# A change to a kernel

A Trainium2 kernel in Tile for eight cores. Each change is traced through the code before it is run; then its result is given, and at the end why.

## The inputs

From the reference program:

~~~python
D_MODEL = 1024
BATCH = 1
SEQ = 512
DEPTH = 2
N_MEM = 256
HEAD_DIM = 64
MIX_WIDTH = D_MODEL
MEM_HEADS = 4
MEM_WIDTH = MEM_HEADS * HEAD_DIM
MAIN_WIDTH = MIX_WIDTH - MEM_WIDTH
SB_HEADS = MAIN_WIDTH // HEAD_DIM
CONV_WIDTH = 3
D_FF = -(-8 * D_MODEL // (3 * 256)) * 256
N_A_LAYERS = DEPTH // 2
N_B_LAYERS = DEPTH - N_A_LAYERS
BLOCK_Q = 128
EPS = 1e-6
kernel_name = "shortconv_stickbreaking_yoco_hybrid"
_drawn_inputs = setup_float32
def setup_float32(seed: int = 0) -> dict:
    key = jax.random.key(0)
    ks = jax.random.split(key, 16)
    f32 = jnp.float32
    def nrm(k, shape, fan_in):
        return jax.random.normal(k, shape, f32) * (fan_in ** -0.5)
    def gain(k, shape):
        return jnp.ones(shape, f32) + 0.02 * jax.random.normal(k, shape, f32)
    x = jax.random.normal(ks[0], (BATCH, SEQ, D_MODEL), f32)
    mem = jax.random.normal(ks[1], (BATCH, N_MEM, D_MODEL), f32)
    return {
        "x": x,
        "mem": mem,
        "mix_norm": gain(ks[2], (DEPTH, D_MODEL)),
        "a_in": nrm(ks[3], (N_A_LAYERS, D_MODEL, 3 * MAIN_WIDTH + MEM_WIDTH), D_MODEL),
        "conv_w": nrm(ks[4], (N_A_LAYERS, CONV_WIDTH, MAIN_WIDTH), CONV_WIDTH),
        "b_in": nrm(ks[5], (N_B_LAYERS, D_MODEL, MAIN_WIDTH + MEM_WIDTH), D_MODEL),
        "kv_norm": gain(ks[6], (D_MODEL,)),
        "w_kv_shared": nrm(ks[7], (D_MODEL, 2 * MAIN_WIDTH), D_MODEL),
        "w_mem_kv": nrm(ks[8], (DEPTH, D_MODEL, 2 * MEM_WIDTH), D_MODEL),
        "w_o": nrm(ks[9], (DEPTH, MIX_WIDTH, D_MODEL), MIX_WIDTH),
        "ffn_norm": gain(ks[10], (DEPTH, D_MODEL)),
        "w_gate": nrm(ks[11], (DEPTH, D_MODEL, D_FF), D_MODEL),
        "w_up": nrm(ks[12], (DEPTH, D_MODEL, D_FF), D_MODEL),
        "w_down": nrm(ks[13], (DEPTH, D_FF, D_MODEL), D_FF),
        "mem_norm": gain(ks[14], (D_MODEL,)),
        "final_norm": gain(ks[15], (D_MODEL,)),
    }
def setup_float32(seed=0):
    import zlib
    import numpy as np
    out = dict(_drawn_inputs(seed))
    spreads = {}
    factors = {'kv_norm': 19.279, 'ffn_norm': 3.429, 'mem_norm': 8.0, 'final_norm': 8.218}
    for name, (base, spread) in spreads.items():
        noise = np.random.default_rng([zlib.crc32(name.encode()), seed]).standard_normal(out[name].shape)
        drawn = base * np.exp(spread * noise) if base else spread * noise
        out[name] = __import__('jax').numpy.asarray(drawn.astype(out[name].dtype))
    for name, factor in factors.items():
        out[name] = (out[name] * factor).astype(out[name].dtype)
    return out
def setup_inputs():
    return {k: jnp.asarray(v).astype(jnp.bfloat16) for k, v in setup_float32(0).items()}
~~~

## The kernel

This version passes the check below.

~~~python
import numpy as np
import ml_dtypes
import concourse.bass as bass
from concourse import mybir
F32 = mybir.dt.float32
BF = mybir.dt.bfloat16
HF = mybir.dt.float16
ACT = mybir.ActivationFunctionType
ALU = mybir.AluOpType
AX = mybir.AxisListType
CORES = ("core_a", "core_b", "hbm")
EPS = 1e-6
NSEM = 37
FW = (128, 128, 96)
def input_shard_spec():
    return {
        "x": (None, None, CORES),
        "mem": (None, None, CORES),
        "mix_norm": (None, CORES),
        "kv_norm": (CORES,),
        "ffn_norm": (None, CORES),
        "mem_norm": (CORES,),
        "final_norm": (CORES,),
        "w_o": (None, None, CORES),
        "w_gate": (None, None, CORES),
        "w_up": (None, None, CORES),
        "w_down": (None, None, CORES),
    }
def _consts():
    w = np.zeros((8, 128, 640), np.float32)
    s = np.arange(128)
    for c in range(8):
        par = c % 2
        w[c, :, 0:128] = np.eye(128)
        w[c, :, 128:256] = -(s[:, None] > s[None, :]).astype(np.float32)
        w[c, :, 256:384] = -1.0
        w[c, :, 384:512] = np.where(s[:, None] >= s[None, :], -1e9, 0.0)
        w[c, :, 512:576] = np.where(s[:, None] >= 2 * np.arange(64)[None, :] + par, -1e9, 0.0)
        w[c, :, 576] = 1.0 - par
        w[c, :, 577] = par
        w[c, :, 578:600] = 1.0
    return w.astype(ml_dtypes.bfloat16)
def kview(ap):
    return ap.rearrange("(k p) f -> p k f", p=128)
def kernel(tc, ins, outs):
    nc = tc.nc
    E = mybir.EngineType
    pid = nc.sync.partition_id()
    pidP = nc.tensor.partition_id()
    pidA = nc.scalar.partition_id()
    table = nc.inline_tensor(_consts(), name="ctable")
    with tc.sbuf_pool(name="sb", bufs=1) as sb, tc.psum_pool(name="ps", bufs=1) as pp:
        with tc.manual_schedule(engines={E.PE, E.DVE, E.Activation, E.Pool, E.SP}):
            _body(tc, ins, outs[0], sb, pp, table, pid, pidP, pidA)
def _body(tc, ins, out, sb, pp, table, pid, pidP, pidA):
    nc = tc.nc
    parP = pidP % 2
    PE, DVE, SCA, POOL, SP = nc.tensor, nc.vector, nc.scalar, nc.gpsimd, nc.sync
    mul, add, sub, mx_, mn_ = ALU.mult, ALU.add, ALU.subtract, ALU.max, ALU.min
    def S(shape, dt, name, bufs=1, tag=None):
        return sb.tile(shape, dt, name=name, tag=tag or name, bufs=bufs)
    def P(name, dt=F32, n=512):
        return pp.tile([128, n], dt, name=name, tag="mm", bufs=8)
    def H(h):
        return slice(h * 256, h * 256 + 256)
    def after(inst, dep):
        tc.add_manual_dep(inst.ins, dep.ins.name,
                          mybir.DependencyInfo(mybir.DependencyClass.Sync, mybir.DependencyReason.DATA),
                          reason="load order")
    zer = S([128, 512], BF, "zer")
    DVE.memset(zer[:], 0.0)
    def warm(n, name):
        ps = P("warm_" + name)
        for _ in range(n):
            PE.matmul(ps[:], lhsT=zer[:, 0:128], rhs=zer[:], start=True, stop=True)
    xs = S([128, 4, 128], BF, "xs")
    ms = S([128, 2, 128], BF, "ms")
    ident = S([128, 128], BF, "ident")
    cst = S([128, 448], BF, "cst")
    gr1 = S([3, 128], BF, "gr1")
    gr2 = S([6, 128], BF, "gr2")
    Gb = S([128, 128], BF, "Gb")
    DVE.memset(gr2[:], 0.0)
    onesb = S([128, 1], BF, "onesb")
    DVE.memset(onesb[:], 1.0)
    tab = table[bass.ds(pid, 1)].rearrange("a p f -> (a p) f")
    SCA.dma_start(out=ident[:], in_=table[0, :, 0:128])
    SP.dma_start(out=xs[:], in_=ins["x"][0].rearrange("(j p) d -> p j d", p=128))
    SCA.dma_start(out=gr1[0:2, :], in_=ins["mix_norm"][:, :])
    SCA.dma_start(out=gr1[2:3, :], in_=ins["mem_norm"][:].unsqueeze(0))
    SCA.dma_start(out=gr2[3:6, 0:96], in_=ins["conv_w"][0, :, bass.ds(pidA * 96, 96)])
    SCA.dma_start(out=gr2[1:3, :], in_=ins["ffn_norm"][:, :])
    SCA.dma_start(out=gr2[0:1, :], in_=ins["kv_norm"][:].unsqueeze(0))
    parb = S([128, 2], BF, "parb")
    SCA.dma_start(out=parb[:], in_=table[bass.ds(pidA, 1), :, 576:578].rearrange("a p f -> (a p) f"))
    half_pid = pid // 2
    a_in = kview(ins["a_in"][0])
    wqm0 = S([128, 8, 64], BF, "wqm0")
    wmk = S([128, 8, 2, 64], BF, "wmk")
    wmv = S([128, 8, 2, 64], BF, "wmv")
    wa = [S([128, 8, 96], BF, f"wa{i}") for i in range(3)]
    def load_wa(i):
        return SP.dma_start(out=wa[i][:], in_=a_in[:, :, bass.ds(pid * 96 + 768 * i, 96)])
    def load_wmk(l):
        return SP.dma_start(out=wmk[:, :, l, :], in_=kview(ins["w_mem_kv"][l])[:, :, bass.ds(half_pid * 64, 64)])
    def load_wmv(l):
        return SP.dma_start(out=wmv[:, :, l, :], in_=kview(ins["w_mem_kv"][l])[:, :, bass.ds(half_pid * 64 + 256, 64)])
    load_wa(1)
    SP.dma_start(out=ms[:], in_=ins["mem"][0].rearrange("(j p) d -> p j d", p=128))
    SP.dma_start(out=wqm0[:], in_=a_in[:, :, bass.ds(half_pid * 64 + 2304, 64)])
    wom = [S([64, 4, 128], BF, f"wom{l}") for l in range(2)]
    wo_main0 = S([96, 8, 128], BF, "wo_main0")
    wo1 = S([128, 8, 128], BF, "wo1")
    wg, wu, wd = [], [], []
    def alloc_ffn(l):
        wg.append(S([128, 8, 352], BF, f"wg{l}", tag="wg"))
        wu.append(S([128, 8, 352], BF, f"wu{l}", tag="wu"))
        wd.append((S([128, 8, 2, 128], BF, f"wd{l}_a", tag="wda"), S([96, 8, 128], BF, f"wd{l}_b", tag="wdb")))
    def load_gu(l, kh):
        ks = slice(kh * 4, kh * 4 + 4)
        return (SP.dma_start(out=wg[l][:, ks], in_=kview(ins["w_gate"][l])[:, ks]),
                SP.dma_start(out=wu[l][:, ks], in_=kview(ins["w_up"][l])[:, ks]))
    def load_down(l):
        wdr = ins["w_down"][l].rearrange("(r f) d -> f r d", r=8)
        return [SP.dma_start(out=wd[l][0][:], in_=wdr[0:256].rearrange("(p j) r d -> p r j d", j=2)),
                SP.dma_start(out=wd[l][1][:], in_=wdr[256:352])]
    def ffcols(j):
        return slice(j, 256, 2) if j < 2 else slice(256, 352)
    b_in = kview(ins["b_in"][0])
    wkv = kview(ins["w_kv_shared"][:, :])
    wq = S([128, 8, 192], BF, "wq")
    wk = S([128, 8, 128], BF, "wk")
    wv = S([128, 8, 128], BF, "wv")
    hf = pid * 64 + half_pid * 64
    hs = half_pid * 192 + 128
    xg0t = S([128, 2, 8, 256], HF, "xg0")
    xg0 = [xg0t[:, h] for h in range(2)]
    gg = S([128, 8, 2], F32, "gg")
    mg = S([128, 8, 256], HF, "mg")
    ss0 = S([128, 8, 6], F32, "ss0")
    ym = [S([64, 8, 128], HF, f"ym{h}") for h in range(2)]
    yc = [S([96, 8, 256], HF, f"yc{h}") for h in range(2)]
    xf = [S([128, 8, 256], HF, f"xf{h}") for h in range(2)]
    ssf = [[S([128, 8, 2], F32, f"ssf{l}_{h}") for h in range(2)] for l in range(2)]
    hid = [[S([FW[j], 8, 256], HF, f"hid_{j}{h}") for h in range(2)] for j in range(3)]
    x2gt = S([128, 2, 8, 256], HF, "x2gt")
    x2g = [x2gt[:, h] for h in range(2)]
    ss2 = [S([128, 8, 2], F32, f"ss2{h}") for h in range(2)]
    yat = [S([128, 8, 256], HF, f"yat{h}") for h in range(2)]
    og = [xg0[0], S([128, 8, 128], HF, "og1"), S([128, 8, 128], HF, "og2")]
    sso = [S([128, 8, 2], F32, "sso0"), S([128, 8, 1], F32, "sso1"), S([128, 8, 1], F32, "sso2")]
    shared = [*xg0, gg, mg, ss0, *ym, *yc, *xf, *ssf[0], *ssf[1], *hid[0], *hid[1], *hid[2], *x2g, *ss2, *yat, *sso, *og[1:]]
    def full(t):
        return t if isinstance(t, bass.AP) else t[:]
    hx = S([128, 8], F32, "nhalf")
    POOL.memset(hx[:], -0.5)
    q1 = S([128, 512], HF, "q1")
    with tc.collective(replica_groups=[list(range(8))], shared_outs=[full(t) for t in shared], sems=NSEM) as cc:
        used = [0]
        open_ = {}
        def gather(dst, src, group=None, last=False):
            if group in open_:
                sem, n0, dsts = open_[group]
            else:
                sem, n0, dsts = cc.sems[used[0]], 0, []
                used[0] += 1
            dst = full(dst)
            n0 += cc.remote_dma_broadcast_einops(dst, src, remote_sem=sem, repeat="R p f -> S p R f")
            dsts = dsts + [dst]
            if group is None or last:
                cc.wait_inc(sem, n0, acquire=dsts)
                open_.pop(group, None)
            else:
                open_[group] = (sem, n0, dsts)
        def sumsq(dst, src, tag):
            sq = S([128, 512], BF, "sq_" + tag, bufs=2, tag="sq")
            SCA.activation(sq[:, 0:256], src, ACT.Square)
            def rest():
                ps = P("ssp_" + tag)
                for j in range(2):
                    PE.matmul(ps[:, j:j + 1], lhsT=sq[:, j * 128:(j + 1) * 128], rhs=one, start=True, stop=True)
                sl_ = S([128, 2], F32, "ssl" + tag)
                p = DVE.tensor_copy(sl_[:], ps[:, 0:2])
                gather(dst, sl_[:])
                return p
            return rest
        def mean_sq(gss, n, tag):
            t = S([128, 8], F32, "rs_" + tag, bufs=2, tag="rs")
            DVE.reduce_sum(t[:, 0:n], gss.rearrange("p r n -> p n r"), axis=AX.X)
            t2 = S([128, 8], F32, "rs2_" + tag, bufs=2, tag="rs2")
            DVE.tensor_scalar(t2[:, 0:n], t[:, 0:n], 1.0 / 1024.0, EPS, op0=mul, op1=add)
            return t2
        def rstd(dst, gss, n, tag, dst32=None):
            t2 = mean_sq(gss, n, tag)
            POOL.tensor_tensor(dst, t2[:, 0:n], hx[:, 0:n], op=ALU.pow)
            if dst32 is not None:
                POOL.tensor_tensor(dst32, t2[:, 0:n], hx[:, 0:n], op=ALU.pow)
        def bcast_ps(r, n, tag):
            ps = P("bc_" + tag)
            for j in range(n):
                PE.matmul(ps[:, j * 128:(j + 1) * 128], lhsT=r[:, j:j + 1].to_broadcast([128, 128]),
                          rhs=identh[:], start=True, stop=True)
            return ps
        def bcast(dst, r, n, tag, dve=False):
            ps = bcast_ps(r, n, tag)
            if dve:
                DVE.tensor_copy(dst, ps[:, 0:n * 128])
            else:
                SCA.activation(dst, ps[:, 0:n * 128], ACT.Copy)
        SCA.preload_act_table_set("exp_and_others")
        warm(7, "a")
        gc1p = P("gc1p", BF, 1024)
        PE.transpose(gc1p[:, 0:3], gr1[:], ident[0:3, 0:3])
        xps = [P(f"xps{h}", BF, 1024) for h in range(2)]
        for j in range(4):
            PE.transpose(xps[j // 2][:, (j % 2) * 128:(j % 2 + 1) * 128], xs[:, j, :], ident[:])
        gc1 = S([128, 3], F32, "gc1")
        DVE.tensor_copy(gc1[:], gc1p[:, 0:3])
        xT_g = S([128, 512], HF, "xT_g")
        negT, neg1, maskF, maskS = cst[:, 0:128], cst[:, 128:256], cst[:, 256:384], cst[:, 384:448]
        one = onesb[:]
        p = DVE.tensor_scalar(xT_g[:, H(0)], xps[0][:, 0:256], gc1[:, 0:1], None, op0=mul)
        gather(xg0[0], xT_g[:, H(0)])
        after(load_wa(2), p)
        load_wa(0)
        load_wmk(0)
        warm(2, "a2")
        sq0 = S([128, 512], BF, "sq_x", bufs=2, tag="sq")
        for h in range(2):
            SCA.activation(sq0[:, H(h)], xps[h][:, 0:256], ACT.Square)
        mps = P("mps", BF, 1024)
        for j in range(2):
            PE.transpose(mps[:, j * 128:(j + 1) * 128], ms[:, j, :], ident[:])
        mT_g = S([128, 256], HF, "mT_g")
        DVE.tensor_scalar(mT_g[:], mps[:, 0:256], gc1[:, 2:3], None, op0=mul)
        sqm = S([128, 512], BF, "sq_m", bufs=2, tag="sq")
        SCA.activation(sqm[:, 0:256], mps[:, 0:256], ACT.Square)
        warm(5, "a3")
        ssp = P("ssp0")
        for j in range(6):
            src = sq0[:, j * 128:(j + 1) * 128] if j < 4 else sqm[:, (j - 4) * 128:(j - 3) * 128]
            PE.matmul(ssp[:, j:j + 1], lhsT=src, rhs=one, start=True, stop=True)
        ssl0 = S([128, 6], F32, "ssl0")
        p = DVE.tensor_copy(ssl0[:], ssp[:, 0:6])
        gather(ss0, ssl0[:])
        gather(mg, mT_g[:])
        p = DVE.tensor_scalar(xT_g[:, H(1)], xps[1][:, 0:256], gc1[:, 0:1], None, op0=mul)
        gather(xg0[1], xT_g[:, H(1)])
        after(load_wmv(0), p)
        SP.dma_start(out=cst[:, 0:448], in_=tab[:, 128:576])
        SP.dma_start(out=wo_main0[:], in_=ins["w_o"][0, 0:768, :].rearrange("(r p) d -> p r d", p=96))
        SP.dma_start(out=wom[0][:], in_=ins["w_o"][0, 768:1024, :].rearrange("(h p) d -> p h d", p=64))
        load_wmk(1)
        alloc_ffn(0)
        xT = S([128, 512], F32, "xT", bufs=2, tag="xres")
        for h in range(2):
            DVE.tensor_copy(xT[:, H(h)], xps[h][:, 0:256])
        identh = S([128, 128], HF, "identh")
        DVE.tensor_copy(identh[:], ident[:])
        par = S([128, 2], F32, "par")
        DVE.tensor_copy(par[:], parb[:])
        par8 = S([128, 2], F32, "par8")
        DVE.tensor_scalar(par8[:], par[:], 0.125, None, op0=mul)
        gc2 = S([128, 6], F32, "gc2")
        g_ffn = [gc2[:, 1:2], gc2[:, 2:3]]
        dg = S([96, 3, 96], HF, "dg")
        xTgf = S([128, 512], F32, "xTgf", tag="xgf")
        cu = S([96, 514], HF, "cu")
        DVE.memset(cu[:, 0:2], 0.0)
        def second_gains():
            ps = P("gc2p", BF, 1024)
            PE.transpose(ps[:, 0:6], gr2[:], ident[0:6, 0:6])
            DVE.tensor_copy(gc2[:], ps[:, 0:6])
            ggl = S([128, 2], F32, "ggl")
            DVE.tensor_copy(ggl[:, 0:1], gc1[:, 1:2])
            DVE.tensor_copy(ggl[:, 1:2], gc2[:, 0:1])
            gather(gg, ggl[:])
        class MemAttn:
            def __init__(s, l):
                s.l, s.st = l, [{}, {}]
            def q(s, i, w, xt):
                ps = s.st[i]["qps"] = P(f"qm{s.l}{i}")
                for k in range(8):
                    PE.matmul(ps[0:64, 0:128], lhsT=w(k), rhs=xt[:, i, k, bass.ds(parP * 128, 128)], start=k == 0, stop=k == 7)
            def select(s, i, r, dve=False):
                n = f"{s.l}{i}"
                q = s.st[i]["q"] = S([64, 128], HF, "qsel" + n, tag=f"qsel{i}")
                if dve:
                    DVE.tensor_copy(q[:], s.st[i]["qps"][0:64, 0:128])
                else:
                    SCA.activation(q[:], s.st[i]["qps"][0:64, 0:128], ACT.Copy)
                t = S([128, 1], F32, "sct" + n)
                sc = s.st[i]["sc"] = S([128, 1], F32, "sc" + n)
                DVE.tensor_scalar(t[:], r[:, 2 * i:2 * i + 1], par8[:, 0:1], None, op0=mul)
                DVE.scalar_tensor_tensor(sc[:], r[:, 2 * i + 1:2 * i + 2], par8[:, 1:2], t[:], op0=mul, op1=add)
            def scores(s, i, kT):
                n = f"{s.l}{i}"
                sp = s.st[i]["s"] = P("msc" + n)
                PE.matmul(sp[:, 0:256], lhsT=s.st[i]["q"][:], rhs=kT[:], start=True, stop=True)
                mx = S([128, 1], F32, "mx" + n)
                DVE.reduce_max(mx[:], sp[:, 0:256], axis=AX.X)
                nb = s.st[i]["nb"] = S([128, 1], F32, "nb" + n)
                DVE.scalar_tensor_tensor(nb[:], mx[:], -1.0, s.st[i]["sc"][:], op0=mul, op1=mul)
            def exps(s, i):
                n = f"{s.l}{i}"
                pe = s.st[i]["pe"] = S([128, 256], F32, "pe" + n, tag=f"pe{i}")
                sm = s.st[i]["sm"] = S([128, 1], F32, "sm" + n)
                SCA.activation(pe[:], s.st[i]["s"][:, 0:256], ACT.Exp, bias=s.st[i]["nb"][:], scale=s.st[i]["sc"][:], accum_out=sm[:])
            def norm(s, i):
                n = f"{s.l}{i}"
                rc = S([128, 1], F32, "rc" + n)
                DVE.reciprocal(rc[:], s.st[i]["sm"][:])
                pn = s.st[i]["pn"] = S([128, 256], HF, "pn" + n, tag=f"pn{i}")
                DVE.tensor_scalar(pn[:], s.st[i]["pe"][:], rc[:], None, op0=mul)
            def transp(s, i, act=False):
                n = f"{s.l}{i}"
                pt = P("pt" + n, HF, 1024)
                for kt in range(2):
                    PE.transpose(pt[:, kt * 128:(kt + 1) * 128], s.st[i]["pn"][:, kt * 128:(kt + 1) * 128], identh[:])
                pT = s.st[i]["pT"] = S([128, 256], HF, "pT" + n, tag=f"pT{i}")
                if act:
                    SCA.activation(pT[:], pt[:, 0:256], ACT.Copy)
                else:
                    DVE.tensor_copy(pT[:], pt[:, 0:256])
            def out(s, i, v, act=False):
                n = f"{s.l}{i}"
                yo = P("yo" + n)
                for kt in range(2):
                    PE.matmul(yo[0:64, 0:128], lhsT=v[:, kt, s.l * 64:(s.l + 1) * 64], rhs=s.st[i]["pT"][:, kt * 128:(kt + 1) * 128],
                              start=kt == 0, stop=kt == 1)
                ys = S([64, 128], HF, "yms" + n, tag=f"yms{i}")
                p = SCA.activation(ys[:], yo[0:64, 0:128], ACT.Copy) if act else DVE.tensor_copy(ys[:], yo[0:64, 0:128])
                gather(ym[i], ys[:])
                return p
        def proj(w, M, rhs, ps, h):
            for k in range(8):
                PE.matmul(ps[0:M, 0:256], lhsT=w(k), rhs=rhs[h][:, k, :], start=k == 0, stop=k == 7)
        def mem_k(l):
            ps = P(f"mk{l}")
            for k in range(8):
                PE.matmul(ps[0:64, 0:256], lhsT=wmk[:, k, l, :], rhs=mg[:, k, :], start=k == 0, stop=k == 7)
            t = S([64, 256], HF, f"kTm{l}")
            DVE.tensor_tensor(t[:], ps[0:64, 0:256], rBm[0:64, :], op=mul)
            return t
        vm = S([128, 2, 128], HF, "vm")
        def mem_v(l):
            ps = P(f"mv{l}")
            for i in range(2):
                for k in range(8):
                    PE.matmul(ps[:, i * 64:(i + 1) * 64], lhsT=mg[:, k, i * 128:(i + 1) * 128], rhs=wmv[:, k, l, :],
                              start=k == 0, stop=k == 7)
            for i in range(2):
                SCA.activation(vm[:, i, l * 64:(l + 1) * 64], ps[:, i * 64:(i + 1) * 64], ACT.Copy, scale=r0[:, 4 + i:5 + i])
        r0 = S([128, 6], F32, "r0")
        r0h = S([128, 6], HF, "r0h")
        rr = S([128, 4], F32, "rr")
        rrh = S([128, 4], BF, "rrh")
        rrl = S([128, 4], BF, "rrl")
        def norms0():
            t2 = mean_sq(ss0[:], 6, "0")
            for c in (0, 4, 2):
                POOL.tensor_tensor(r0h[:, c:c + 2], t2[:, c:c + 2], hx[:, 0:2], op=ALU.pow)
            DVE.reciprocal(rr[:], t2[:, 0:4])
            DVE.tensor_copy(rrh[:], rr[:])
            DVE.tensor_tensor(rrl[:], rr[:], rrh[:], op=sub)
        rBm = S([128, 256], F32, "rBm")
        y0 = S([96, 512], HF, "y0")
        m0 = MemAttn(0)
        class Conv:
            def __init__(s, h):
                s.h = h
            def c(s):
                s.cps = P(f"cps{s.h}")
                proj(lambda k: wa[1][:, k, :], 96, xg0, s.cps, s.h)
                s.c_ = S([96, 256], F32, f"c{s.h}", bufs=2, tag="c_")
                SCA.activation(s.c_[:], s.cps[0:96, 0:256], ACT.Copy)
            def u(s):
                ps = P(f"ups{s.h}")
                proj(lambda k: wa[2][:, k, :], 96, xg0, ps, s.h)
                s.cur = S([96, 256], F32, f"cur{s.h}", bufs=2, tag="cur")
                DVE.tensor_tensor(s.cur[:], ps[0:96, 0:256], s.c_[:], op=mul)
            def b(s):
                ps = P(f"bps{s.h}")
                proj(lambda k: wa[0][:, k, :], 96, xg0, ps, s.h)
                s.b_ = S([96, 256], F32, f"b{s.h}", bufs=2, tag="b_")
                SCA.activation(s.b_[:], ps[0:96, 0:256], ACT.Copy)
            def norms(s):
                s.bc = [P(f"bc0{s.h}"), None]
                for j in range(2):
                    c = 2 * s.h + j
                    for t, r in enumerate((rrh, rrl)):
                        PE.matmul(s.bc[0][:, j * 128:(j + 1) * 128], lhsT=r[:, c:c + 1].to_broadcast([128, 128]),
                                  rhs=ident[:], start=t == 0, stop=t == 1)
                s.bc[1] = bcast_ps(r0h[:, 2 * s.h:2 * s.h + 2], 2, f"1{s.h}")
                DVE.tensor_tensor(cu[:, 2 + s.h * 256:258 + s.h * 256], s.bc[0][0:96, 0:256], s.cur[:], op=mul)
                s.br = S([96, 256], F32, f"br{s.h}", bufs=2, tag="br")
                DVE.tensor_tensor(s.br[:], s.bc[1][0:96, 0:256], s.b_[:], op=mul)
            def conv(s):
                ps = P(f"conv{s.h}")
                for i in range(3):
                    PE.matmul(ps[0:96, 0:256], lhsT=dg[:, i, :], rhs=cu[:, s.h * 256 + i:s.h * 256 + i + 256],
                              start=i == 0, stop=i == 2)
                p = DVE.tensor_tensor(y0[:, H(s.h)], ps[0:96, 0:256], s.br[:], op=mul)
                gather(yc[s.h], y0[:, H(s.h)])
                return p
        c0, c1 = Conv(0), Conv(1)
        qw0 = lambda k: wqm0[:, k, :]
        warm(2, "b")
        c0.c()
        m0.q(0, qw0, xg0t)
        second_gains()
        for i in range(3):
            DVE.tensor_scalar(dg[:, i, :], ident[0:96, 0:96], gc2[0:96, 3 + i:4 + i], None, op0=mul)
        norms0()
        c0.u()
        c0.b()
        c0.norms()
        bcast(rBm[:], r0h[:, 4:6], 2, "m")
        DVE.tensor_copy(r0[:], r0h[:])
        kT0 = mem_k(0)
        m0.select(0, r0)
        p = c0.conv()
        after(load_gu(0, 0)[0], p)
        load_wmv(1)
        m0.scores(0, kT0)
        m0.exps(0)
        c1.c()
        m0.norm(0)
        mem_v(0)
        c1.u()
        m0.transp(0)
        m0.q(1, qw0, xg0t)
        p = m0.out(0, vm)
        after(load_gu(0, 1)[0], p)
        m0.select(1, r0)
        c1.b()
        m0.scores(1, kT0)
        m0.exps(1)
        DVE.tensor_scalar(xTgf[:], xT[:], g_ffn[0], None, op0=mul)
        def send_x(dst, dst_ss, acc, res_g, res, gcol, h, l, x_new, then=None):
            pay = S([128, 256], HF, f"pay{l}{h}", bufs=2, tag="pay")
            p = DVE.scalar_tensor_tensor(pay[:], acc, gcol, res_g[:, H(h)], op0=mul, op1=add)
            gather(dst[h], pay[:])
            if then:
                then()
            DVE.tensor_tensor(x_new[:, H(h)], acc, res[:, H(h)], op=add)
            return p, sumsq(dst_ss[h], x_new[:, H(h)], f"f{l}{h}")
        x1 = S([128, 512], F32, "x1", bufs=2, tag="xres")
        def wo0(h):
            acc = P(f"wo0{h}")
            for r in range(8):
                PE.matmul(acc[:, 0:256], lhsT=wo_main0[:, r, :], rhs=yc[h][:, r, :], start=r == 0, stop=False)
            for m in range(4):
                PE.matmul(acc[:, 0:256], lhsT=wom[0][:, m, :], rhs=ym[h][:, 2 * m:2 * m + 2, :], start=False, stop=m == 3)
            return send_x(xf, ssf[0], acc[:, 0:256], xTgf, xT, g_ffn[0], h, 0, x1)
        p, sum00 = wo0(0)
        c1.norms()
        c1.conv()
        m0.norm(1)
        kTm1 = mem_k(1)
        m0.transp(1)
        sum00()
        mem_v(1)
        p = m0.out(1, vm)
        a = SP.dma_start(out=wk[:, :, 0:64], in_=wkv[:, :, bass.ds(hs, 64)])
        after(a, p)
        SP.dma_start(out=wk[:, :, 64:128], in_=wkv[:, :, bass.ds(hf, 64)])
        load_down(0)
        SP.dma_start(out=Gb[:], in_=ins["final_norm"][:].unsqueeze(0).to_broadcast([128, 128]))
        SCA.preload_act_table_set("silu_and_others")
        def ffn(l, mid, hooks, between, finish, pieces):
            rB = S([128, 512], F32, f"rBf{l}", bufs=2, tag="rB")
            hl = [S([FW[j], 512], HF, f"hl{l}_{j}", tag=f"hl{j}") for j in range(3)]
            def evac(gu, j, h):
                M = FW[j]
                gs = S([128, 256], HF, f"gs{l}{j}{h}", bufs=2, tag="gs")
                DVE.tensor_tensor(gs[0:M], gu[0:M, 0:256], rB[0:M, H(h)], op=mul)
                sg = S([128, 256], HF, f"sg{l}{j}{h}", bufs=2, tag="sg")
                SCA.activation(sg[0:M], gs[0:M], ACT.Silu)
                us = S([128, 256], HF, f"us{l}{j}{h}", bufs=2, tag="us")
                DVE.tensor_tensor(us[0:M], gu[0:M, 256:512], rB[0:M, H(h)], op=mul)
                p = DVE.tensor_tensor(hl[j][:, H(h)], us[0:M], sg[0:M], op=mul)
                if h == 0 or (l == 1 and j < 2):
                    gather(hid[j][h], hl[j][:, H(h)], f"hid{l}{h}", j == 2 - h)
                else:
                    gather(hid[j][h], hl[j][:, H(h)])
                if j == 2 and h == 0:
                    rstd(rrs[1][:], ssf[l][1][:], 2, f"f{l}1")
                hooks(j, h, p)
            last_sum = None
            rrs = [S([128, 2], HF, f"rf{l}{h}") for h in range(2)]
            wait = None
            for n in range(6):
                h, j = n // 3, n % 3
                M = FW[j]
                gu = P(f"gu{l}{j}{h}")
                for w, o in ((wg[l], 0), (wu[l], 256)):
                    for k in range(8):
                        PE.matmul(gu[0:M, o:o + 256], lhsT=w[:, k, ffcols(j)], rhs=xf[h][:, k, :],
                                  start=k == 0, stop=k == 7)
                    if n == 1 and o == 0 and l == 1:
                        last_sum = mid()
                    if j == 1 and o == 0:
                        bcast(rB[:, H(h)], rrs[h], 2, f"f{l}{h}")
                        if h or l:
                            evac(*wait)
                if n == 0:
                    rstd(rrs[0][:], ssf[l][0][:], 2, f"f{l}0")
                    if l == 0:
                        last_sum = mid()
                if n == 1:
                    last_sum()
                    if l == 0:
                        evac(*wait)
                if j:
                    evac(gu, j, h)
                wait = (gu, j, h)
            for n, (h, c0_, c1_) in enumerate(pieces):
                if l == 1:
                    dps = []
                    for t0 in range(c0_, c1_, 128):
                        dp = P(f"dn1{n}{t0}")
                        t = h * 256 + t0
                        PE.matmul(dp[:, 0:128], lhsT=x3h[:, t:t + 128], rhs=identh[:], start=True, stop=False)
                        for j in range(3):
                            for r in range(8):
                                PE.matmul(dp[:, 0:128], lhsT=hid[j][h][:, r, t0:t0 + 128],
                                          rhs=wd[l][0][:, r, j, :] if j < 2 else wd[l][1][:, r, :],
                                          start=False, stop=(j == 2 and r == 7))
                        dps.append(dp)
                    finish(n, dps)
                    continue
                dp = P(f"dn{l}{n}")
                for j in range(3):
                    for r in range(8):
                        PE.matmul(dp[:, 0:c1_ - c0_], lhsT=wd[l][0][:, r, j, :] if j < 2 else wd[l][1][:, r, :],
                                  rhs=hid[j][h][:, r, c0_:c1_], start=(j == 0 and r == 0), stop=(j == 2 and r == 7))
                        if n == 1 and j == 1 and r == 3:
                            between()
                finish(n, dp)
        wqh = S([128, 8, 192], HF, "wqh")
        wkh = S([128, 8, 128], HF, "wkh")
        wvh = S([128, 8, 128], HF, "wvh")
        gq8 = S([128, 8], F32, "gq8")
        DVE.tensor_scalar(gq8[:], gg[:, :, 0], 0.125, None, op0=mul)
        def scale_w(dst, src, c, g):
            for k in range(8):
                if k < 4:
                    DVE.tensor_scalar(dst[:, k, c], src[:, k, c], g(k), None, op0=mul)
                else:
                    SCA.activation(dst[:, k, c], src[:, k, c], ACT.Copy, scale=g(k))
        gkv = lambda k: gg[:, k, 1:2]
        gm = lambda k: gg[:, k, 0:1]
        def hooks0(j, h, p):
            if (j, h) == (0, 0):
                a = SP.dma_start(out=wv[:, :, 0:64], in_=wkv[:, :, bass.ds(hf + 768, 64)])
                after(a, p)
                SP.dma_start(out=wv[:, :, 64:128], in_=wkv[:, :, bass.ds(hs + 768, 64)])
            elif (j, h) == (2, 0):
                a = SP.dma_start(out=wq[:, :, 128:192], in_=b_in[:, :, bass.ds(half_pid * 64 + 768, 64)])
                after(a, p)
                scale_w(wqh, wq, slice(0, 128), lambda k: gq8[:, k:k + 1])
            elif (j, h) == (1, 0):
                scale_w(wkh, wk, slice(0, 128), gkv)
            elif (j, h) == (1, 1):
                scale_w(wvh, wv, slice(0, 128), gkv)
            elif (j, h) == (2, 1):
                scale_w(wqh, wq, slice(128, 192), gm)
        r2 = S([128, 4], F32, "r2")
        r2h = S([128, 4], HF, "r2h")
        x2 = S([128, 512], F32, "x2", bufs=2, tag="xres")
        sums2 = []
        x2gf = S([128, 512], F32, "x2gf", tag="xgf2")
        def finish0(h, dp):
            if h == 1:
                rstd(r2h[:, 0:2], ss2[0][:], 2, "20", r2[:, 0:2])
            pay = S([128, 256], HF, f"pay2{h}", bufs=2, tag="pay")
            DVE.tensor_tensor(pay[:], dp[:, 0:256], x1[:, H(h)], op=add)
            gather(x2g[h], pay[:])
            DVE.tensor_tensor(x2[:, H(h)], dp[:, 0:256], x1[:, H(h)], op=add)
            if h == 0:
                x2gf_(0)
            sums2.append(sumsq(ss2[h], x2[:, H(h)], f"2{h}"))
            if h == 0:
                SCA.preload_act_table_set("softplus")
        def x2gf_(h):
            DVE.tensor_scalar(x2gf[:, H(h)], x2[:, H(h)], g_ffn[1], None, op0=mul)
        def between0():
            sums2[0]()
        def mid0():
            p, f = wo0(1)
            a = SP.dma_start(out=wq[:, :, 0:64], in_=b_in[:, :, bass.ds(hs, 64)])
            after(a, p)
            SP.dma_start(out=wq[:, :, 64:128], in_=b_in[:, :, bass.ds(hf, 64)])
            return f
        ffn(0, mid0, hooks0, between0, finish0, ((0, 0, 256), (1, 0, 256)))
        rB2 = S([128, 512], F32, "rB2", bufs=2, tag="rB")
        v1 = S([128, 4, 128], HF, "v1")
        kT1 = S([128, 512], HF, "kT1")
        m1 = MemAttn(1)
        qw1 = lambda k: wqh[:, k, 128:192]
        kq = [None, None]
        def k_proj(h):
            kq[h] = (P(f"kps{h}"), P(f"qps1{h}"))
            proj(lambda k: wkh[:, k, :], 128, x2g, kq[h][0], h)
        def q_proj(h, ks=range(8)):
            for k in ks:
                PE.matmul(kq[h][1][:, 0:256], lhsT=wqh[:, k, 0:128], rhs=x2g[h][:, k, :], start=k == 0, stop=k == 7)
        def k_evac(h):
            DVE.tensor_tensor(kT1[:, H(h)], kq[h][0][:, 0:256], rB2[:, H(h)], op=mul)
        def q_evac(h):
            DVE.tensor_tensor(q1[:, H(h)], kq[h][1][:, 0:256], rB2[:, H(h)], op=mul)
        def v_proj(h):
            ps = P(f"vps{h}")
            for i in range(2):
                for k in range(8):
                    PE.matmul(ps[:, i * 128:(i + 1) * 128], lhsT=x2g[h][:, k, i * 128:(i + 1) * 128], rhs=wvh[:, k, :],
                              start=k == 0, stop=k == 7)
            return ps
        def v_evac(h, ps):
            for i in range(2):
                DVE.tensor_scalar(v1[:, 2 * h + i, :], ps[:, i * 128:(i + 1) * 128], r2[:, 2 * h + i:2 * h + i + 1], None, op0=mul)
        class Chunk:
            def __init__(s, name, *parts):
                s.name, s.parts, o = name, [], 0
                for qb, w in parts:
                    s.parts.append((qb, w, o))
                    o += (qb + 1) * w
                s.n = o
            def z(s):
                s.zp = z = P("z" + s.name)
                for qb, w, o in s.parts:
                    if w == 128:
                        rows, mask = slice(64, 128), maskF
                        q = q1[rows, qb * 128:(qb + 1) * 128]
                    else:
                        rows, mask = slice(0, 64), maskS
                        q = q1[rows].rearrange("p (i two) -> p two i", two=2)[:, bass.ds(parP, 1), qb * 64:(qb + 1) * 64]
                        q = q.rearrange("p a f -> p (a f)")
                    for kt in range(qb + 1):
                        last = kt == qb
                        c = slice(o + kt * w, o + (kt + 1) * w)
                        PE.matmul(z[:, c], lhsT=kT1[rows, kt * 128:(kt + 1) * 128], rhs=q, start=True, stop=not last)
                        if last:
                            PE.matmul(z[:, c], lhsT=ident[:], rhs=mask, start=False, stop=True)
            def soft(s):
                n = s.n
                s.L = S([128, 512], F32, "L" + s.name, bufs=3, tag="L")
                SCA.activation(s.L[:, 0:n], s.zp[:, 0:n], ACT.Softplus)
            def spls(s):
                n = s.n
                s.sp = S([128, 512], BF, "sp" + s.name, bufs=4, tag="sp")
                POOL.tensor_copy(s.sp[:, 0:n], s.L[:, 0:n])
                s.ls = S([128, 512], BF, "ls" + s.name, bufs=4, tag="ls")
                DVE.tensor_tensor(s.ls[:, 0:n], s.zp[:, 0:n], s.L[:, 0:n], op=sub)
            def tail(s):
                n = s.n
                s.tl = tl = P("tl" + s.name)
                PE.matmul(tl[:, 0:n], lhsT=ident[:], rhs=s.ls[:, 0:n], start=True, stop=False)
                for qb, w, o in s.parts:
                    for d in range(1, qb + 1):
                        m = (qb + 1 - d) * w
                        PE.matmul(tl[:, o:o + m], lhsT=neg1, rhs=s.sp[:, o + d * w:o + d * w + m], start=False, stop=False)
                PE.matmul(tl[:, 0:n], lhsT=negT, rhs=s.sp[:, 0:n], start=False, stop=True)
            def a(s):
                s.av = S([128, 512], HF, "a" + s.name, bufs=5, tag="av")
                SCA.activation(s.av[:, 0:s.n], s.tl[:, 0:s.n], ACT.Exp)
            def out(s, yps, i):
                qb, w, o = s.parts[i]
                if w == 128:
                    dst, v = yps[0][0:64, (qb % 2) * 128:(qb % 2) * 128 + 128], v1[:, :, 0:64]
                else:
                    dst, v = yps[1][:, (qb % 2) * 64:(qb % 2) * 64 + 64], v1[:]
                for kt in range(qb + 1):
                    PE.matmul(dst, lhsT=v[:, kt, :], rhs=s.av[:, o + kt * w:o + (kt + 1) * w], start=kt == 0, stop=kt == qb)
        cA, cB, cC = Chunk("A", (3, 128)), Chunk("B", (3, 64), (2, 64)), Chunk("C", (2, 128))
        cD, cE = Chunk("D", (1, 128), (0, 128)), Chunk("E", (1, 64), (0, 64))
        def yout(h, yps):
            yl = S([128, 256], HF, f"yl{h}")
            SCA.activation(yl[0:64, :], yps[0][0:64, 0:256], ACT.Copy)
            p = DVE.tensor_tensor(yl[64:128, :].rearrange("p (i two) -> p two i", two=2),
                              yps[1][64:128, 0:128].unsqueeze(1).to_broadcast([64, 2, 128]),
                              par[64:128].unsqueeze(2).to_broadcast([64, 2, 128]), op=mul)
            gather(yat[h], yl[:])
            return p
        x3 = S([128, 512], F32, "x3", bufs=2, tag="xres")
        def wo1_(h, then=None):
            acc = P(f"wo1{h}")
            for r in range(8):
                PE.matmul(acc[:, 0:256], lhsT=wo1[:, r, :], rhs=yat[h][:, r, :], start=r == 0, stop=False)
            for m in range(4):
                PE.matmul(acc[:, 0:256], lhsT=wom[1][:, m, :], rhs=ym[h][:, 2 * m:2 * m + 2, :], start=False, stop=m == 3)
            _, f = send_x(xf, ssf[1], acc[:, 0:256], x2gf, x2, g_ffn[1], h, 1, x3, then)
            return f
        k_proj(0)
        q_proj(0, range(4))
        late = sums2[1]()
        alloc_ffn(1)
        wo1v = ins["w_o"][1, 0:768, :].rearrange("(p t d) c -> d p t c", t=3, d=64)
        wo1d = wo1[:].rearrange("d (p t) c -> d p t c", t=2)
        a = SP.dma_start(out=wo1d[0:64, :, 0, :], in_=wo1v[:, :, 0, :])
        after(a, late)
        SP.dma_start(out=wo1d[0:64, :, 1, :], in_=wo1v[:, :, 1, :])
        for t in range(2):
            SP.dma_start(out=wo1d[64:128, :, t, :], in_=wo1v[:, :, 2, :])
        SP.dma_start(out=wom[1][:], in_=ins["w_o"][1, 768:1024, :].rearrange("(h p) d -> p h d", p=64))
        load_gu(1, 0)
        load_gu(1, 1)
        bcast(rB2[:, H(0)], r2h[:, 0:2], 2, "20")
        q_proj(0, range(4, 8))
        m1.q(0, qw1, x2gt)
        k_evac(0)
        q_evac(0)
        rstd(r2h[:, 2:4], ss2[1][:], 2, "21", r2[:, 2:4])
        cD.z()
        cE.z()
        cD.soft()
        cE.soft()
        SCA.preload_act_table_set("exp_and_others")
        k_proj(1)
        cD.spls()
        cE.spls()
        m1.select(0, r2, dve=True)
        cD.tail()
        cE.tail()
        m1.scores(0, kTm1)
        cD.a()
        cE.a()
        bcast(rB2[:, H(1)], r2h[:, 2:4], 2, "21", dve=True)
        m1.exps(0)
        SCA.preload_act_table_set("softplus")
        q_proj(1)
        k_evac(1)
        m1.norm(0)
        q_evac(1)
        vp = v_proj(0)
        m1.transp(0)
        v_evac(0, vp)
        cA.z()
        cA.soft()
        m1.out(0, vm)
        yA = P("yAf"), P("yAs")
        for i in range(2):
            cD.out(yA, i)
        for i in range(2):
            cE.out(yA, i)
        p = yout(0, yA)
        after(load_down(1)[0], p)
        cB.z()
        cC.z()
        cB.soft()
        cC.soft()
        SCA.preload_act_table_set("exp_and_others")
        cA.spls()
        cB.spls()
        cC.spls()
        vp = v_proj(1)
        m1.q(1, qw1, x2gt)
        m1.select(1, r2, dve=True)
        v_evac(1, vp)
        x2gf_(1)
        def m1_scores():
            m1.scores(1, kTm1)
            m1.exps(1)
        sum10 = wo1_(0, m1_scores)
        cA.tail()
        cB.tail()
        cA.a()
        cB.a()
        m1.norm(1)
        sum10()
        cC.tail()
        m1.transp(1)
        cC.a()
        m1.out(1, vm)
        yB = P("yBf"), P("yBs")
        cB.out(yB, 0)
        cB.out(yB, 1)
        cA.out(yB, 0)
        cC.out(yB, 0)
        yout(1, yB)
        SCA.preload_act_table_set("silu_and_others")
        epsb = S([128, 1], F32, "epsb")
        POOL.memset(epsb[:], EPS)
        ros = {}
        def final_r(n, w):
            t = S([128, 2], F32, f"rso{n}")
            DVE.reduce_sum(t[:, 0:w], sso[n][:, :, 0:w].rearrange("p r n -> p n r"), axis=AX.X)
            sd = S([128, 2], F32, f"sdo{n}")
            SCA.activation(sd[:, 0:w], t[:, 0:w], ACT.Sqrt, bias=epsb[:], scale=1.0 / 1024.0)
            ros[n] = S([128, 2], F32, f"ro{n}")
            DVE.reciprocal(ros[n][:, 0:w], sd[:, 0:w])
        def final_out(n, j):
            ob = S([128, 8, 128], BF, f"ob{n}{j}", bufs=4, tag="ob")
            DVE.tensor_scalar(ob[:], og[n][:, :, j * 128:(j + 1) * 128], ros[n][:, j:j + 1], None, op0=mul)
            t0 = (n + j + (n > 0)) * 128
            SP.dma_start(out=out[0, t0:t0 + 128, :].rearrange("p (r d) -> p r d", r=8), in_=ob[:])
        PIECES = ((0, 0, 256), (1, 0, 128), (1, 128, 256))
        x3h = S([128, 512], HF, "x3h")
        def finish1(n, dps):
            if n == 0:
                SCA.preload_act_table_set("sqrt_and_others")
            w = len(dps)
            sl_ = S([128, 2], F32, f"sslo{n}")
            junk = S([128, 512], BF, f"sqo{n}", bufs=2, tag="sq")
            pay = S([128, 2, 128], HF, f"payo{n}", bufs=2, tag="pay")
            for j in range(w):
                SCA.activation(junk[:, j * 128:(j + 1) * 128], dps[j][:, 0:128], ACT.Square, accum_out=sl_[:, j:j + 1])
                DVE.tensor_tensor(pay[:, j, :], dps[j][:, 0:128], Gb[:], op=mul)
            gather(sso[n], sl_[:, 0:w], "o0" if n == 0 else None)
            gather(og[n], pay[:, 0:w].rearrange("p j f -> p (j f)"), "o0" if n == 0 else None, True)
            if n == 1:
                final_r(0, 2)
                final_out(0, 0)
            if n == 2:
                final_out(0, 1)
                final_r(1, 1)
                final_out(1, 0)
                final_r(2, 1)
                final_out(2, 0)
        def hooks1(j, h, p):
            if (j, h) == (2, 0):
                DVE.tensor_copy(x3h[:], x3[:])
        ffn(1, lambda: wo1_(1), hooks1, lambda: None, finish1, PIECES)
~~~

## The check

Each version is built for the chip and then run in the instruction-level simulator with its race detector on. The run must end, and the outputs must be finite and agree with the reference within bounds. A version can fail by a data race, a semaphore race, a deadlock, NaN or inf, wrong values, a read of memory that it has not written, or a refusal by the build. The simulator fills memory that was never written with NaN and refuses most reads of bytes that still belong to an earlier tile. Tile gives a tile its slot at its first write; tiles of one tag take their slots in the order in which the code first writes them, while other ready work may be reordered; a deadlock over slots is found when the kernel is built.

## Change 1, to the kernel above

~~~diff
--- before.py
+++ after.py
@@ -10,7 +10,7 @@
 AX = mybir.AxisListType
 CORES = ("core_a", "core_b", "hbm")
 EPS = 1e-6
-NSEM = 37
+NSEM = 34
 FW = (128, 128, 96)
 def input_shard_spec():
     return {
@@ -330,7 +330,7 @@
                               start=kt == 0, stop=kt == 1)
                 ys = S([64, 128], HF, "yms" + n, tag=f"yms{i}")
                 p = SCA.activation(ys[:], yo[0:64, 0:128], ACT.Copy) if act else DVE.tensor_copy(ys[:], yo[0:64, 0:128])
-                gather(ym[i], ys[:])
+                gather(ym[i], ys[:], "y10" if n == "10" else "yc1" if n == "01" else None, n == "01") if n != "11" else gather(ym[i], ys[:], "y11")
                 return p
         def proj(w, M, rhs, ps, h):
             for k in range(8):
@@ -369,9 +369,12 @@
         class Conv:
             def __init__(s, h):
                 s.h = h
-            def c(s):
+            def c(s, mid=None):
                 s.cps = P(f"cps{s.h}")
-                proj(lambda k: wa[1][:, k, :], 96, xg0, s.cps, s.h)
+                for k in range(8):
+                    if k == 4 and mid:
+                        mid()
+                    PE.matmul(s.cps[0:96, 0:256], lhsT=wa[1][:, k, :], rhs=xg0[s.h][:, k, :], start=k == 0, stop=k == 7)
                 s.c_ = S([96, 256], F32, f"c{s.h}", bufs=2, tag="c_")
                 SCA.activation(s.c_[:], s.cps[0:96, 0:256], ACT.Copy)
             def u(s):
@@ -401,7 +404,7 @@
                     PE.matmul(ps[0:96, 0:256], lhsT=dg[:, i, :], rhs=cu[:, s.h * 256 + i:s.h * 256 + i + 256],
                               start=i == 0, stop=i == 2)
                 p = DVE.tensor_tensor(y0[:, H(s.h)], ps[0:96, 0:256], s.br[:], op=mul)
-                gather(yc[s.h], y0[:, H(s.h)])
+                gather(yc[s.h], y0[:, H(s.h)], "yc1" if s.h else None)
                 return p
         c0, c1 = Conv(0), Conv(1)
         qw0 = lambda k: wqm0[:, k, :]
@@ -422,14 +425,15 @@
         p = c0.conv()
         after(load_gu(0, 0)[0], p)
         load_wmv(1)
-        m0.scores(0, kT0)
-        m0.exps(0)
-        c1.c()
+        def m0_scores():
+            m0.scores(0, kT0)
+            m0.exps(0)
+        c1.c(m0_scores)
+        mem_v(0)
         m0.norm(0)
-        mem_v(0)
+        m0.q(1, qw0, xg0t)
+        m0.transp(0)
         c1.u()
-        m0.transp(0)
-        m0.q(1, qw0, xg0t)
         p = m0.out(0, vm)
         after(load_gu(0, 1)[0], p)
         m0.select(1, r0)
@@ -437,14 +441,14 @@
         m0.scores(1, kT0)
         m0.exps(1)
         DVE.tensor_scalar(xTgf[:], xT[:], g_ffn[0], None, op0=mul)
-        def send_x(dst, dst_ss, acc, res_g, res, gcol, h, l, x_new, then=None):
+        def send_x(dst, dst_ss, acc, res_g, res, gcol, h, l, x_new):
             pay = S([128, 256], HF, f"pay{l}{h}", bufs=2, tag="pay")
             p = DVE.scalar_tensor_tensor(pay[:], acc, gcol, res_g[:, H(h)], op0=mul, op1=add)
             gather(dst[h], pay[:])
-            if then:
-                then()
-            DVE.tensor_tensor(x_new[:, H(h)], acc, res[:, H(h)], op=add)
-            return p, sumsq(dst_ss[h], x_new[:, H(h)], f"f{l}{h}")
+            def residual():
+                DVE.tensor_tensor(x_new[:, H(h)], acc, res[:, H(h)], op=add)
+                return sumsq(dst_ss[h], x_new[:, H(h)], f"f{l}{h}")
+            return p, residual
         x1 = S([128, 512], F32, "x1", bufs=2, tag="xres")
         def wo0(h):
             acc = P(f"wo0{h}")
@@ -453,11 +457,12 @@
             for m in range(4):
                 PE.matmul(acc[:, 0:256], lhsT=wom[0][:, m, :], rhs=ym[h][:, 2 * m:2 * m + 2, :], start=False, stop=m == 3)
             return send_x(xf, ssf[0], acc[:, 0:256], xTgf, xT, g_ffn[0], h, 0, x1)
-        p, sum00 = wo0(0)
+        p, res00 = wo0(0)
         c1.norms()
+        sum00 = res00()
+        kTm1 = mem_k(1)
         c1.conv()
         m0.norm(1)
-        kTm1 = mem_k(1)
         m0.transp(1)
         sum00()
         mem_v(1)
@@ -508,10 +513,10 @@
                     rstd(rrs[0][:], ssf[l][0][:], 2, f"f{l}0")
                     if l == 0:
                         last_sum = mid()
-                if n == 1:
-                    last_sum()
-                    if l == 0:
-                        evac(*wait)
+                    if n == 2 - (l == 0) and o == 256 - 256 * l:
+                        last_sum()
+                if n == 1 and l == 0:
+                    evac(*wait)
                 if j:
                     evac(gu, j, h)
                 wait = (gu, j, h)
@@ -559,9 +564,9 @@
             elif (j, h) == (2, 0):
                 a = SP.dma_start(out=wq[:, :, 128:192], in_=b_in[:, :, bass.ds(half_pid * 64 + 768, 64)])
                 after(a, p)
+                scale_w(wkh, wk, slice(0, 128), gkv)
+            elif (j, h) == (0, 1):
                 scale_w(wqh, wq, slice(0, 128), lambda k: gq8[:, k:k + 1])
-            elif (j, h) == (1, 0):
-                scale_w(wkh, wk, slice(0, 128), gkv)
             elif (j, h) == (1, 1):
                 scale_w(wvh, wv, slice(0, 128), gkv)
             elif (j, h) == (2, 1):
@@ -589,6 +594,7 @@
             sums2[0]()
         def mid0():
             p, f = wo0(1)
+            f = f()
             a = SP.dma_start(out=wq[:, :, 0:64], in_=b_in[:, :, bass.ds(hs, 64)])
             after(a, p)
             SP.dma_start(out=wq[:, :, 64:128], in_=b_in[:, :, bass.ds(hf, 64)])
@@ -681,16 +687,16 @@
             p = DVE.tensor_tensor(yl[64:128, :].rearrange("p (i two) -> p two i", two=2),
                               yps[1][64:128, 0:128].unsqueeze(1).to_broadcast([64, 2, 128]),
                               par[64:128].unsqueeze(2).to_broadcast([64, 2, 128]), op=mul)
-            gather(yat[h], yl[:])
+            gather(yat[h], yl[:], f"y1{h}", True)
             return p
         x3 = S([128, 512], F32, "x3", bufs=2, tag="xres")
-        def wo1_(h, then=None):
+        def wo1_(h):
             acc = P(f"wo1{h}")
             for r in range(8):
                 PE.matmul(acc[:, 0:256], lhsT=wo1[:, r, :], rhs=yat[h][:, r, :], start=r == 0, stop=False)
             for m in range(4):
                 PE.matmul(acc[:, 0:256], lhsT=wom[1][:, m, :], rhs=ym[h][:, 2 * m:2 * m + 2, :], start=False, stop=m == 3)
-            _, f = send_x(xf, ssf[1], acc[:, 0:256], x2gf, x2, g_ffn[1], h, 1, x3, then)
+            _, f = send_x(xf, ssf[1], acc[:, 0:256], x2gf, x2, g_ffn[1], h, 1, x3)
             return f
         k_proj(0)
         q_proj(0, range(4))
@@ -759,23 +765,23 @@
         m1.select(1, r2, dve=True)
         v_evac(1, vp)
         x2gf_(1)
-        def m1_scores():
-            m1.scores(1, kTm1)
-            m1.exps(1)
-        sum10 = wo1_(0, m1_scores)
+        res10 = wo1_(0)
+        m1.scores(1, kTm1)
+        m1.exps(1)
+        sum10 = res10()
         cA.tail()
         cB.tail()
         cA.a()
         cB.a()
         m1.norm(1)
+        cC.tail()
+        cC.a()
+        m1.transp(1)
         sum10()
-        cC.tail()
-        m1.transp(1)
-        cC.a()
-        m1.out(1, vm)
         yB = P("yBf"), P("yBs")
         cB.out(yB, 0)
         cB.out(yB, 1)
+        m1.out(1, vm)
         cA.out(yB, 0)
         cC.out(yB, 0)
         yout(1, yB)
@@ -821,4 +827,4 @@
         def hooks1(j, h, p):
             if (j, h) == (2, 0):
                 DVE.tensor_copy(x3h[:], x3[:])
-        ffn(1, lambda: wo1_(1), hooks1, lambda: None, finish1, PIECES)
+        ffn(1, lambda: wo1_(1)(), hooks1, lambda: None, finish1, PIECES)
~~~

### Trace

1. Hunks in order.
 - `NSEM = 37` becomes 34, the number of semaphores taken by `tc.collective`.
 - `MemAttn.out`: `ym[i]` joins groups "yc1" (n "01", last), "y10" and "y11". For "00" the group stays None.
 - `Conv.c`: the projection is unrolled, with a callback at k == 4.
 - `Conv.conv`: `yc[1]` opens group "yc1".
 - Layer 0 order: `m0_scores` goes inside `c1.c`; `mem_v(0)`, `m0.q(1)` and `m0.transp(0)` move.
 - `send_x` returns a `residual` closure, which itself returns the sumsq closure. `res00` is called after `c1.norms()`, and `mem_k(1)` moves before `c1.conv()`.
 - `ffn`: the place where `last_sum()` is called, and its condition.
 - `hooks0`: `wkh` scaling moves to (2,0), `wqh` scaling to (0,1).
 - `mid0` gains `f = f()`; `yout` gets group `y1{h}` with last True; `wo1_` loses `then`.
 - Layer 1 order: `cC`, `sum10` and `m1.out(1)` move. The last `ffn` call passes `lambda: wo1_(1)()`.

2. Groups. Does each open group close before its destination is read?
 - "yc1" opens in `c1.conv()` and closes in `m0.out(1, vm)` (n == "01"). `yc[1]` and `ym[1]` are first read in `wo0(1)`, called from `mid0` inside `ffn(0, ...)`, which is later.
 - "y10" opens in `m1.out(0, vm)` and closes in `yout(0, yA)`; its reader is `wo1_(0)`, later.
 - "y11" opens in `m1.out(1, vm)`, now between `cB.out` and `cA.out`, and closes in `yout(1, yB)`; its reader is `wo1_(1)` in `ffn(1, ...)`.
 - `n0 +=` accumulates the count of both sends, and `acquire=dsts` lists both destinations. Closed by `cc.wait_inc(sem, n0, acquire=dsts)`.

3. Semaphore count, assuming every sumsq closure runs. xg0[0], ss0, mg, xg0[1], gg make 5; yc[0], ym[0], xf[0], "yc1" and ssf[0][0] make 10; xf[1] and ssf[0][1] make 12; "hid00" 13; three for h = 1 make 16; x2g and ss2 twice make 20; "y10" and "y11" 22; layer 1 xf twice and ssf twice 26; "hid10", "hid11" and hid[2][1] 29; "o0" 30; sso and og for n = 1 and 2 make 34. The constant fits that count exactly, and the three merged sends explain 37 minus 3. The assumption about the closures is tested in step 6.

4. `Conv.c` with `mid`. For c1, k = 0..3 accumulate into `cps1`, then `scores` writes its own tile `msc00`, then k = 4..7 continue with start False.
 - Could `first_mm` of the scores clear bits of `cps1`? Two live PSUM tiles have different banks, and the Trainium skill's PSUM page limits the clearing to the bank written. It cannot.
 - Cycle? ACT runs `exps(0)` before the `c_` copy. `exps` needs PE scores and DVE `nb`, neither of which needs `c_`. `u()` on DVE needs `c_`, which comes after. Closed.
 - `m0.transp(0)` still follows `m0.norm(0)`, which writes `pn`, and `m0.out(0)` still follows both `mem_v(0)` and `transp`. Closed.

5. PSUM pressure (tag "mm", 8 slots).
 - In layer 0, `acc` of `wo0(0)` now lives across `bc01` and `bc11` until `res00()`. That is three live tiles beside already evacuated ones.
 - In layer 1, `acc` lives across `msc11` until `res10()`, one tile later. `tlA`, `tlB`, `tlC`, `pt11`, `ssp_f10` follow and drain in order. `yBs`, `yo11`, `yBf` overlap by three. No eighth successor precedes a required reader.
 - The `sq` tag has two slots; `sq_f10` is read by `sum10()` before another `sq` tile is written. Closed.

6. `ffn`. The new lines after the diff are, with their indentation:
 `if n == 0:`
 `    rstd(rrs[0][:], ssf[l][0][:], 2, f"f{l}0")`
 `    if l == 0:`
 `        last_sum = mid()`
 `    if n == 2 - (l == 0) and o == 256 - 256 * l:`
 `        last_sum()`
 `if n == 1 and l == 0:`
 The added `if` stands in the same column as `rstd(...)` and `if l == 0:`, while the removed `if n == 1:` stood one level further out. So the added test is inside `if n == 0:`. Is it ever true?
 - l = 0: the test asks n == 1, but the enclosing block gives n == 0. False.
 - l = 1: the test asks n == 2, again with n == 0. False.
 - Trips n = 1..5 skip the whole block.
 No other line of `ffn` calls `last_sum`; the old call under `if n == 1:` is removed. The closure is assigned (n = 0 for l = 0, n = 1 for l = 1) and never run.

7. What does that closure hold? `mid0` runs `p, f = wo0(1)` and `f = f()`. The second call does the residual add and the ACT Square into `sq_f01`, and returns `rest`. Only `rest` does the matmuls with `one`, the copy to `sl_`, and `gather(dst, sl_[:])` with `dst = ssf[0][1]`. For l = 1, `wo1_(1)()` likewise returns the `rest` for `ssf[1][1]`. So neither `ssf[0][1]` nor `ssf[1][1]` gets a local or a remote write. Step 3's count is corrected: 32 semaphores are used of 34. Whether unused ones matter is not shown, and the forecast does not rest on it.

8. Does anything else write `ssf[0][1]`? Its tile is `S([128, 8, 2], F32, f"ssf{l}_{h}")` with a tag of its own, so it shares no slot with older data. No memset names it. It appears in `shared`, which only declares it, in `wo0` as `ssf[0]` through `send_x`, and in `evac`.

9. Is it read? In layer 0, trip n = 2 gives h = 0, j = 2, so `if j: evac(gu, j, h)` runs and reaches `if j == 2 and h == 0: rstd(rrs[1][:], ssf[l][1][:], 2, f"f{l}1")`. `rstd` calls `mean_sq`, whose `DVE.reduce_sum(t[:, 0:n], gss.rearrange("p r n -> p n r"), axis=AX.X)` reads 128 by 16 fp32 values that nobody wrote. No wait stands in front of it, because the `cc.wait_inc` for this destination was in the uncalled closure. The first consumer is therefore a read of unwritten memory, on every core and every schedule. Left to run on, NaN fill would pass through `pow` into `rrs[1]`, then `rB[:, H(1)]`, then every hid of h = 1.

10. Remaining places, briefly.
 - `hooks0` (2,0) scales `wkh` from `wk`, loaded before `ffn(0)`. The (0,1) branch scales `wqh[0:128]` from `wq` columns 0:128, loaded in `mid0` at n = 0. Both finish before `k_proj(0)`. Closed.
 - `sum00` and `sum10` are called by name, so `ssf[0][0]` and `ssf[1][0]` are gathered; `rstd(rrs[0]...)` at n = 0 is served.
 - `x1`, `x3` halves are written by `residual` in `mid`, before `finish0` and before `hooks1` copies `x3` at (2,0). Closed.

11. Weighing. The regrouped semaphores, the reorderings and PSUM use close. The dead condition in `ffn` is certain. Its first effect is the `reduce_sum` over `ssf[0][1]`, which has no writer at all; NaN on the way would be the consequence of that same read. No ordering fault or slot cycle was found ahead of it. The forecast is a read of never-written memory, with NaN as the nearest alternative label.

Verdict before the run: it reads memory that it has not written, or goes out of bounds (chance of passing: 3 in 100).

### Result

The version read memory that it had not written, or went out of bounds.

~~~text
concourse.bass_interp.WorkerFailure: Worker process crashed during simulation: 1 (exit code 1), 2 (exit code 1), 3 (exit code 1), 4 (exit code 1), 5 (exit code 1), 6 (exit code 1), 7 (exit code 1), 8 (exit code 1)
Worker 1 raised RuntimeError: Attempt to read data for sbuf tensor ssf0_1_156 (id: 40) accessed memory that's uninitialized
(The other workers' errors are in this exception's `raised`, and on stderr.)
~~~

## Trying a fix

Steps 6 to 9 already found it: `ssf0_1_156` is the tile `ssf[0][1]`, read by `mean_sq`, because `last_sum()` stands under `if n == 0:`. The repair moves the test into the loop over `w, o`, where its condition on `o` has meaning.

~~~diff
--- before.py
+++ after.py
@@ -510,10 +510,10 @@
                         if h or l:
                             evac(*wait)
+                    if n == 2 - (l == 0) and o == 256 - 256 * l:
+                        last_sum()
                 if n == 0:
                     rstd(rrs[0][:], ssf[l][0][:], 2, f"f{l}0")
                     if l == 0:
                         last_sum = mid()
-                    if n == 2 - (l == 0) and o == 256 - 256 * l:
-                        last_sum()
                 if n == 1 and l == 0:
                     evac(*wait)
~~~

The closure now runs once per layer: at n = 1, o = 256 for l = 0 and at n = 2, o = 0 for l = 1. Both follow `mid()` and precede `evac` with j == 2 and h == 0, so each `ssf[l][1]` is gathered before `rstd` reads it. The two gathers bring the semaphores from 32 to 34, exactly `NSEM`. Each adds one short-lived PSUM tile. The residual risk is an ordering fault elsewhere that the early stop hid. Chance of passing: 90 in 100.

The patched version passed the check.

The pass confirms that the fault is gone and that no second one behind it fails the check; the patched version was not run on a chip. The patch cures the fault: both closures run after `mid()` and before their reader, and no `after` edge is added. It gives up no part of the change. One moved test serves both layers, so `ssf[1][1]` needs no separate mend; the simulator never reported that tile by itself.

## Why change 1 failed

The rule that decides the case comes from the check: most reads of SBUF that was never written are refused, this `reduce_sum` among them. The code supplies the rest, since the closure from `sumsq` is the sole writer of `ssf[l][1]`. Before the change the unconditional `last_sum()` under `if n == 1:` protected both layers.

On a chip (not run) the code settles harm: the norm of the second token half would come from leftover bytes.

The trace in hindsight. The forecast was right. Step 6 decided it by reading the column of the added `if`; steps 7 to 9 followed the missing closure to its first reader.

Step 10 is false in part: "`x1`, `x3` halves are written by `residual` in `mid`". Only half 1 is written there; half 0 comes from `res00()` and `res10()`, before each `ffn` call. Its conclusion holds, since both precede the readers.

The recount of step 3 gives 34, and step 7's 32 is right with two closures uncalled. Step 7 left open whether unused semaphores matter; the failing run stopped without an answer, and the patched version uses all 34. The result settles that the read itself is refused, before any NaN spreads. The run stopped before layer 1, so `ssf[1][1]` was not reached; the patched version sends it.

To carry over. When a change splits a deferred closure from its call or moves the call under a new condition, evaluate that condition together with every enclosing `if` for each loop trip, and confirm that the closure which writes a gathered buffer is called before the buffer's first read.
